# Hybrid Fourier and spatial-gating encoder block with a gated feed-forward layer

A Trainium2 kernel in Tile, and a series of changes to it. Each change is traced through the code, then its result is given.

The kernel keeps activations in SBUF and streams nearly all weights through `weights`, which loads a 1024-column unit and splits it into a `float32r` high part and a remainder, so that `mm3` forms each product from three matmuls. `by_token` accumulates four PSUM banks per pass with tokens on the partitions, and `by_feature` accumulates one bank with features on the partitions; scalar and vector evacuate the banks, and gpsimd shares the work on the evacuated tiles. Most intermediate tiles share tag `s` with 24 slots, weights use three slots each for `raw`, `hi` and `lo`, and PSUM has eight banks under one tag. The framework derives every semaphore from the order of reads and writes in the code, and a slot is reused only after all accesses to its earlier tile. The Fourier part, the spatial gating, `w_out`, the gate and up projections and the down projection follow one another, the last two alternating by group, with `then` hooks placing small jobs between weight units.

## The reference

~~~python
import jax, jax.numpy as jnp
from jax import lax
import numpy as np
D_MODEL = 2048
BATCH = 1
SEQ = 512
DEPTH = 1
MIX_WIDTH = D_MODEL
FOURIER_HEAD_DIM = 128
FOURIER_HEADS = (MIX_WIDTH // 2) // FOURIER_HEAD_DIM
FOURIER_WIDTH = FOURIER_HEADS * FOURIER_HEAD_DIM
GMLP_HEAD_DIM = 128
GMLP_HEADS = (MIX_WIDTH - FOURIER_WIDTH) // GMLP_HEAD_DIM
GMLP_WIDTH = GMLP_HEADS * GMLP_HEAD_DIM
CHUNK = 128
IN_WIDTH = FOURIER_WIDTH + 2 * GMLP_WIDTH
D_FF = (-(-8 * D_MODEL // (3 * 256))) * 256
EPS = 1e-6
kernel_name = "hybrid_fnet_gmlp_encoder_block"
def rmsnorm(x, g):
    xf = x.astype(jnp.float32)
    y = xf * lax.rsqrt(jnp.mean(xf * xf, axis=-1, keepdims=True) + EPS)
    return (y * g.astype(jnp.float32)).astype(x.dtype)
def fourier_mixer(a, w_fourier):
    b, s, _ = a.shape
    a4 = a.reshape(b, s, FOURIER_HEADS, FOURIER_HEAD_DIM).astype(jnp.float32)
    f = jnp.fft.fftn(a4, axes=(1, 3), norm="ortho").real.astype(a.dtype)
    f = jnp.einsum("bshd,hde->bshe", f, w_fourier)
    return f.reshape(b, s, FOURIER_WIDTH)
def spatial_gating_mixer(u, v, g_sgu, w_spatial, b_spatial):
    b, s, _ = v.shape
    v = rmsnorm(v, g_sgu)
    v5 = v.reshape(b, s // CHUNK, CHUNK, GMLP_HEADS, GMLP_HEAD_DIM)
    sv = jnp.einsum("hpq,bnqhd->bnphd", w_spatial, v5)
    sv = sv + jnp.transpose(b_spatial)[None, None, :, :, None]
    return u * sv.reshape(b, s, GMLP_WIDTH)
def setup_inputs(seed: int = 0) -> dict:
    key = jax.random.key(seed)
    ks = jax.random.split(key, 16)
    f32 = jnp.float32
    L = DEPTH
    x = jax.random.normal(ks[0], (BATCH, SEQ, D_MODEL), f32)
    norm_mix = 1.0 + 0.02 * jax.random.normal(ks[1], (L, D_MODEL), f32)
    w_in = jax.random.normal(ks[2], (L, D_MODEL, IN_WIDTH), f32) * D_MODEL ** -0.5
    w_fourier = jax.random.normal(ks[3], (L, FOURIER_HEADS, FOURIER_HEAD_DIM, FOURIER_HEAD_DIM), f32) * FOURIER_HEAD_DIM ** -0.5
    sgu_norm = 1.0 + 0.02 * jax.random.normal(ks[4], (L, GMLP_WIDTH), f32)
    w_spatial = jax.random.normal(ks[5], (L, GMLP_HEADS, CHUNK, CHUNK), f32) * CHUNK ** -0.5
    b_spatial = 1.0 + 0.02 * jax.random.normal(ks[6], (L, GMLP_HEADS, CHUNK), f32)
    w_out = jax.random.normal(ks[7], (L, MIX_WIDTH, D_MODEL), f32) * MIX_WIDTH ** -0.5
    norm_ffn = 1.0 + 0.02 * jax.random.normal(ks[8], (L, D_MODEL), f32)
    w_gate = jax.random.normal(ks[9], (L, D_MODEL, D_FF), f32) * D_MODEL ** -0.5
    w_up = jax.random.normal(ks[10], (L, D_MODEL, D_FF), f32) * D_MODEL ** -0.5
    w_down = jax.random.normal(ks[11], (L, D_FF, D_MODEL), f32) * D_FF ** -0.5
    norm_final = 1.0 + 0.02 * jax.random.normal(ks[12], (D_MODEL,), f32)
    return {"x": x, "norm_mix": norm_mix, "w_in": w_in, "w_fourier": w_fourier,
            "sgu_norm": sgu_norm, "w_spatial": w_spatial, "b_spatial": b_spatial,
            "w_out": w_out, "norm_ffn": norm_ffn, "w_gate": w_gate, "w_up": w_up,
            "w_down": w_down, "norm_final": norm_final}
def reference(x, norm_mix, w_in, w_fourier, sgu_norm, w_spatial, b_spatial, w_out,
              norm_ffn, w_gate, w_up, w_down, norm_final):
    for l in range(DEPTH):
        h = rmsnorm(x, norm_mix[l])
        z = h @ w_in[l]
        a = z[..., :FOURIER_WIDTH]
        uv = jax.nn.gelu(z[..., FOURIER_WIDTH:])
        u = uv[..., :GMLP_WIDTH]
        v = uv[..., GMLP_WIDTH:]
        y_f = fourier_mixer(a, w_fourier[l])
        y_g = spatial_gating_mixer(u, v, sgu_norm[l], w_spatial[l], b_spatial[l])
        x = x + jnp.concatenate([y_f, y_g], axis=-1) @ w_out[l]
        h2 = rmsnorm(x, norm_ffn[l])
        x = x + (jax.nn.silu(h2 @ w_gate[l]) * (h2 @ w_up[l])) @ w_down[l]
    return rmsnorm(x, norm_final)
_drawn_inputs = setup_inputs
def setup_inputs(seed=0):
    import zlib
    import numpy as np
    out = dict(_drawn_inputs(seed))
    spreads = {}
    factors = {'norm_mix': 3.354,
     'sgu_norm': 24.09,
     'b_spatial': 22.946,
     'norm_ffn': 13.978,
     'norm_final': 8.474}
    for name, (base, spread) in spreads.items():
        noise = np.random.default_rng([zlib.crc32(name.encode()), seed]).standard_normal(out[name].shape)
        drawn = base * np.exp(spread * noise) if base else spread * noise
        out[name] = __import__('jax').numpy.asarray(drawn.astype(out[name].dtype))
    for name, factor in factors.items():
        out[name] = (out[name] * factor).astype(out[name].dtype)
    return out
~~~

## The kernel

This version passes the check below.

~~~python
import math
from contextlib import ExitStack
import numpy as np
import concourse.bass as bass
import concourse.tile as tile
from concourse import mybir
from concourse._compat import with_exitstack
F32 = mybir.dt.float32
F32R = mybir.dt.float32r
BF16 = mybir.dt.bfloat16
AF = mybir.ActivationFunctionType
ALU = mybir.AluOpType
P = 128
D = 2048
S = 512
KT = D // P
NT = S // P
HEADS = 8
GW = HEADS * P
DFF = 5632
FT = DFF // P
EPS = 1e-6
U = 1024
GATE_AT = 2
GELU_C = math.sqrt(2.0 / math.pi)
GROUPS = [4] * 10 + [2, 2]
@with_exitstack
def encoder_block(ctx, tc, a, out):
    nc = tc.nc
    mm = nc.tensor.matmul
    const = ctx.enter_context(tc.tile_pool(name="const", bufs=1))
    wpool = ctx.enter_context(tc.tile_pool(name="w", bufs=3))
    hpool = ctx.enter_context(tc.tile_pool(name="h", bufs=2 * KT))
    spool = ctx.enter_context(tc.tile_pool(name="s", bufs=24))
    small = ctx.enter_context(tc.tile_pool(name="small", bufs=2))
    psum = ctx.enter_context(tc.tile_pool(name="ps", bufs=8, space=bass.MemoryType.PSUM))
    def bank(name):
        return psum.tile([P, S], F32, tag="ps", name=name)
    def slot(name, dtype=F32, shape=(P, U)):
        return spool.tile(list(shape), dtype, tag="s", name=name)
    def htile(name):
        return hpool.tile([P, S], F32R, tag="h", name=name)
    def weights(src, name, pieces=1):
        raw = wpool.tile([P, U], F32, tag="raw", name=f"raw_{name}")
        hi = wpool.tile([P, U], F32R, tag="hi", name=f"hi_{name}")
        lo = wpool.tile([P, U], F32R, tag="lo", name=f"lo_{name}")
        for i in range(pieces):
            c = slice(i * U // pieces, (i + 1) * U // pieces)
            nc.sync.dma_start(raw[:, c], src[:, c])
            nc.scalar.copy(hi[:, c], raw[:, c])
            nc.vector.tensor_sub(lo[:, c], raw[:, c], hi[:, c])
        return hi, lo
    def mm3(ps, lhs, rhs, first, last):
        mm(ps, lhs[0], rhs[0], start=first, stop=False)
        mm(ps, lhs[0], rhs[1], start=False, stop=False)
        mm(ps, lhs[1], rhs[0], start=False, stop=last)
    g_mix = const.tile([P, KT], F32, name="g_mix")
    nc.scalar.dma_start(g_mix, a["norm_mix"])
    ones = const.tile([P, P], F32, name="ones")
    nc.vector.memset(ones, 1.0)
    ident = const.tile([P, P], F32, name="ident")
    eps = const.tile([P, 1], F32, name="eps")
    nc.vector.memset(eps, EPS)
    g_sgu = const.tile([P, HEADS], F32, name="g_sgu")
    g_ffn = const.tile([P, KT], F32, name="g_ffn")
    def rsqrt(dst, ssq, scale, shape, name):
        n = shape[1]
        if n == S:
            w, x = slot(f"rsq_{name}", F32, (P, 2, S)), slot(f"rst_{name}", F32, (P, S))
            var, r, t = w[:, 0, :], w[:, 1, :], x
        else:
            w = small.tile([P, 3 * n], F32, tag=f"rsq{n}", name=f"rsq_{name}")
            var, r, t = w[:, :n], w[:, n : 2 * n], w[:, 2 * n :]
        nc.vector.tensor_scalar(var, ssq, scale, EPS, op0=ALU.mult, op1=ALU.add)
        nc.scalar.activation(t, var, AF.Sqrt)
        nc.vector.reciprocal(r, t)
        nc.vector.tensor_mul(t, r, r)
        nc.vector.tensor_mul(t, t, var)
        nc.vector.tensor_scalar(t, t, -0.5, 1.5, op0=ALU.mult, op1=ALU.add)
        nc.vector.tensor_mul(dst, r, t)
    hT = []
    acc = slot("acc", F32, (P, S))
    xrs = {}
    def load_h(k):
        if k % 2 == 0:
            xrs[k // 2] = slot(f"xr{k}", F32, (P, 2, S))
            if k:
                nc.scalar.dma_start(xrs[k // 2], a["xT"][k // 2])
            else:
                for j in range(2):
                    nc.scalar.dma_start(xrs[0][:, j, :], a["xT"][0][:, j, :])
        xr = xrs[k // 2][:, k % 2, :]
        hi, lo = htile(f"hhi{k}"), htile(f"hlo{k}")
        g = g_mix[:, k : k + 1]
        nc.scalar.mul(hi, xr, g)
        nc.vector.scalar_tensor_tensor(lo, xr, g, hi, op0=ALU.mult, op1=ALU.subtract)
        hT.append((hi, lo))
        if k == 0:
            nc.scalar.activation(acc, xr, AF.Square)
        else:
            sq = slot(f"sq{k}", F32, (P, S))
            nc.scalar.activation(sq, xr, AF.Square)
            nc.gpsimd.tensor_tensor(out=acc, in0=acc, in1=sq, op=ALU.add)
    def by_token(pss, units, nk, lhs, name, per_k=None, then=()):
        then = dict(then)
        for kk in range(nk // 2):
            hi, lo = weights(units[kk], f"{name}_{kk}", 2 if per_k is not None and kk == 0 else 1)
            for j in range(2):
                k = 2 * kk + j
                if per_k is not None:
                    per_k(k)
                h = lhs(k)
                c = slice(j * S, (j + 1) * S)
                for m in range(NT):
                    t = slice(m * P, (m + 1) * P)
                    mm3(pss[m], (h[0][:, t], h[1][:, t]), (hi[:, c], lo[:, c]), k == 0, k == nk - 1)
            for work in then.get(kk, ()):
                work()
    def by_feature(ps, units, nk, rhs, name):
        per = U // P
        for kk in range(nk // per):
            hi, lo = weights(units[kk], f"{name}_{kk}")
            for j in range(per):
                k = kk * per + j
                c = slice(j * P, (j + 1) * P)
                mm3(ps, (hi[:, c], lo[:, c]), rhs(k), k == 0, k == nk - 1)
    def split(src, dst):
        nc.scalar.copy(dst[0], src)
        nc.vector.tensor_sub(dst[1], src, dst[0])
    def pair(name, width=U):
        if width == U:
            return slot(name + "_hi", F32R), slot(name + "_lo", F32R)
        t = slot(name, F32R, (P, 2, S))
        return t[:, 0, :], t[:, 1, :]
    rstd = const.tile([P, NT], F32, name="rstd")
    rstdB = const.tile([P, S], F32, name="rstdB")
    yf = []
    def fourier_evacuate(pss, n, scaled):
        at = slot(f"a{n}a", F32, (P, 2, S)), slot(f"a{n}b", F32, (P, 2, S))
        av = [at[m // 2][:, m % 2, :] for m in range(NT)]
        for m in range(NT):
            if scaled:
                nc.scalar.mul(av[m], pss[m], rstd[:, m : m + 1])
            else:
                nc.scalar.copy(av[m], pss[m])
        return av
    cls, cs, X = [None, None], [None, None], {}
    def fourier_classes(av, n, scaled):
        if not scaled:
            for m in range(NT):
                nc.vector.tensor_scalar_mul(av[m], av[m], rstd[:, m : m + 1])
        tmp = slot(f"at{n}", F32, (P, 2, S))
        e, o = tmp[:, 0, :], tmp[:, 1, :]
        c = slot(f"ac{n}a", F32, (P, 2, S)), slot(f"ac{n}b", F32, (P, 2, S))
        u, v, y0, y2 = c[0][:, 0, :], c[0][:, 1, :], c[1][:, 0, :], c[1][:, 1, :]
        nc.vector.tensor_sub(u, av[0], av[2])
        nc.vector.tensor_sub(v, av[1], av[3])
        nc.vector.tensor_add(e, av[0], av[2])
        nc.vector.tensor_add(o, av[1], av[3])
        nc.vector.tensor_add(y0, e, o)
        nc.vector.tensor_sub(y2, e, o)
        cls[n] = []
        for i, y in enumerate((u, v, y0, y2)):
            p = pair(f"cls{n}_{i}", S)
            split(y, p)
            cls[n].append(p)
    def both(x, c):
        return x[0][:, c], x[1][:, c]
    def head_columns(h):
        return slice((h % 4) * P, (h % 4 + 1) * P)
    def fourier_tokens(h):
        u, v, y0, y2 = (both(x, head_columns(h)) for x in cls[h // 4])
        ps = bank(f"dft{h}")
        b = ps.rearrange("p (b c) -> p b c", c=P)[:, 0::3, :]
        for i, (st, lo_) in enumerate(((u, 0), (v, 256))):
            mm3(b, st, both(par["tab"], slice(lo_, lo_ + 256)), i == 0, i == 1)
        b = ps.rearrange("p (b c) -> p b c", c=64)[:, 2::3, :]
        mm3(b, y2, both(par["tab"], slice(640, 768)), True, True)
        mm3(ps[:, 192:320], y0, both(par["tab"], slice(512, 640)), True, True)
        X[h] = pair(f"X{h}", S)
        split(ps, X[h])
    def fourier_features(h):
        c = head_columns(h)
        E, O = bank(f"E{h}"), bank(f"O{h}")
        mm3(E[:, :258], both(cs[h // 4][0], c), both(X[h], slice(0, 258)), True, True)
        mm3(O[:, :256], both(cs[h // 4][1], c), both(X[h], slice(256, 512)), True, True)
        w = slot(f"ey{h}", F32, (P, 2, S))
        Es, y = w[:, 0, :], w[:, 1, :]
        nc.scalar.copy(Es[:, :258], E[:, :258])
        for sign, op in ((1, ALU.add), (-1, ALU.subtract)):
            d = y[:, 1::4] if sign > 0 else y[:, 511::-4]
            nc.vector.tensor_tensor(d, Es[:, 0:128], O[:, 128:256], op=op)
            d = y[:, 2:256:4] if sign > 0 else y[:, 510:256:-4]
            nc.vector.tensor_tensor(d, Es[:, 128:192], O[:, 64:128], op=op)
            d = y[:, 4:256:4] if sign > 0 else y[:, 508:256:-4]
            nc.vector.tensor_tensor(d, Es[:, 193:256], O[:, 1:64], op=op)
        nc.vector.tensor_copy(y[:, 0::256], Es[:, 192:257:64])
        Y = pair(f"yf{h}", S)
        split(y, Y)
        yf.append(Y)
    par = {}
    def load_tables():
        par["tab"], par["wf"] = slot("tab"), slot("wf")
        nc.scalar.dma_start(par["tab"], a["tables"])
        nc.scalar.dma_start(par["wf"], a["w_fourier"])
    def split_tables():
        for k in ("tab", "wf"):
            raw, par[k] = par[k], pair(k + "s")
            split(raw, par[k])
    def fourier_weights(n):
        cs[n] = []
        for i in range(2):
            ps = bank(f"cs{n}_{i}")
            w = both(par["wf"], slice(n * S, (n + 1) * S))
            mm3(ps, both(par["tab"], slice(768 + i * P, 896 + i * P)), w, True, True)
            p = pair(f"csw{n}_{i}", S)
            split(ps, p)
            cs[n].append(p)
    def token_squares():
        ps = bank("ssq")
        for m in range(NT):
            mm(ps[:, m : m + 1], acc[:, m * P : (m + 1) * P], ones[:, 0:1], start=True, stop=True)
        rsqrt(rstd, ps[:, :NT], 1.0 / D, [P, NT], "mix")
    def token_squares_everywhere():
        ps = bank("ssqB")
        mm(ps, ones, acc, start=True, stop=True)
        rsqrt(rstdB, ps, 1.0 / D, [P, S], "mixB")
    def load_small():
        nc.scalar.dma_start(ident, a["ident"])
        nc.scalar.dma_start(g_sgu, a["sgu_norm"])
        nc.scalar.dma_start(g_ffn, a["norm_ffn"])
    def load_spatial():
        par["wsp"], par["bB"] = slot("wsp"), slot("bB")
        nc.scalar.dma_start(par["wsp"], a["w_spatial"])
        nc.scalar.dma_start(par["bB"], a["b_spatial"].partition_broadcast(P))
    def split_spatial():
        raw, par["wsp"] = par["wsp"], pair("wsps")
        split(raw, par["wsp"])
    pss = [bank(f"a0_{m}") for m in range(NT)]
    by_token(pss, a["w_a"][0], KT, lambda k: hT[k], "a0", load_h, {5: [load_tables], 6: [load_small]})
    av0 = fourier_evacuate(pss, 0, False)
    pss = [bank(f"a1_{m}") for m in range(NT)]
    by_token(
        pss,
        a["w_a"][1],
        KT,
        lambda k: hT[k],
        "a1",
        then={
            1: [token_squares, split_tables],
            3: [lambda: fourier_classes(av0, 0, False)],
            5: [lambda: fourier_weights(0)],
            6: [lambda: fourier_weights(1)],
        },
    )
    av1 = fourier_evacuate(pss, 1, True)
    fourier_classes(av1, 1, True)
    def gelu2(z, s, dst):
        nc.vector.tensor_scalar(s, s, GELU_C * 0.044715, GELU_C, op0=ALU.mult, op1=ALU.add)
        nc.gpsimd.tensor_tensor(out=s, in0=s, in1=z, op=ALU.mult)
        nc.scalar.activation(s, s, AF.Tanh)
        nc.vector.scalar_tensor_tensor(dst, s, 1.0, z, op0=ALU.add, op1=ALU.mult)
    v2 = [slot(f"v2_{m}") for m in range(NT)]
    vss = const.tile([P, NT, 2], F32, name="vss")
    def tokens(h):
        return lambda: fourier_tokens(h)
    def features(h):
        return lambda: fourier_features(h)
    thens = (
        {0: [tokens(0)], **{h: [tokens(h), features(h - 1)] for h in range(1, HEADS)}},
        {0: [features(HEADS - 1), load_spatial], 2: [token_squares_everywhere], 4: [split_spatial]},
    )
    for n in range(2):
        pss = [bank(f"v{n}_{m}") for m in range(NT)]
        by_token(pss, a["w_v"][n], KT, lambda k: hT[k], f"v{n}", then=thens[n])
        for m in range(NT):
            t = slot(f"vt{n}_{m}", F32, (P, 2, S))
            z, s = t[:, 0, :], t[:, 1, :]
            nc.scalar.mul(z, pss[m], rstd[:, m : m + 1])
            nc.scalar.activation(s, z, AF.Square)
            d = v2[m][:, n * S : (n + 1) * S]
            gelu2(z, s, d)
            nc.scalar.activation(s, d, AF.Square, accum_out=vss[:, m, n : n + 1])
    vsum = const.tile([P, NT], F32, name="vsum")
    nc.vector.tensor_add(vsum, vss[:, :, 0], vss[:, :, 1])
    vr = const.tile([P, NT], F32, name="vr")
    rsqrt(vr, vsum, 0.25 / GW, [P, NT], "sgu")
    nc.vector.tensor_scalar_mul(vr, vr, 0.5)
    vn = []
    for m in range(NT):
        hi, lo = pair(f"vn{m}")
        nc.scalar.mul(hi, v2[m], vr[:, m : m + 1])
        nc.vector.scalar_tensor_tensor(lo, v2[m], vr[:, m : m + 1], hi, op0=ALU.mult, op1=ALU.subtract)
        vn.append((hi, lo))
    sv = [t.rearrange("p (a b) -> p a b", b=S) for t in v2]
    def spatial(h):
        ps = bank(f"sv{h}")
        c = slice(h * P, (h + 1) * P)
        for n in range(NT):
            mm3(ps[:, n * P : (n + 1) * P], both(vn[n], c), both(par["wsp"], c), True, True)
        b = par["bB"][:, c].unsqueeze(1).to_broadcast([P, NT, P])
        nc.vector.scalar_tensor_tensor(
            sv[h // 2][:, h % 2, :].rearrange("p (n c) -> p n c", c=P),
            ps.rearrange("p (n c) -> p n c", c=P),
            g_sgu[:, h : h + 1],
            b,
            op0=ALU.mult,
            op1=ALU.add,
        )
    yg = []
    us = []
    def gate(h):
        z = us[h]
        nc.vector.scalar_tensor_tensor(z, z, 0.5, sv[h // 2][:, h % 2, :], op0=ALU.mult, op1=ALU.mult)
        Y = pair(f"yg{h}", S)
        split(z, Y)
        yg.append(Y)
    for h in range(HEADS):
        ps = bank(f"u{h}")
        by_feature(ps, a["w_u"][h], KT, lambda k: hT[k], f"u{h}")
        t = slot(f"ut{h}", F32, (P, 2, S))
        z, s = t[:, 0, :], t[:, 1, :]
        nc.vector.tensor_mul(z, ps, rstdB)
        nc.scalar.activation(s, z, AF.Square)
        gelu2(z, s, z)
        us.append(z)
        if h == GATE_AT:
            for i in range(HEADS):
                spatial(i)
            for i in range(h):
                gate(i)
        if h >= GATE_AT:
            gate(h)
    mix = yf + yg
    x2 = [[slot(f"x2_{m}_{i}") for i in range(2)] for m in range(NT)]
    for m in range(NT):
        for i in range(2):
            nc.sync.dma_start(x2[m][i], a["x"][m * P : (m + 1) * P, i * U : (i + 1) * U])
    def x2c(m, n):
        return x2[m][n // 2][:, (n % 2) * S : (n % 2 + 1) * S]
    xss = const.tile([P, NT, 4], F32, name="xss")
    h2 = []
    def transposes(n):
        for i in range(4):
            c = 4 * n + i
            ps = bank(f"xt{c}")
            for m in range(NT):
                nc.tensor.transpose(ps[:, m * P : (m + 1) * P], x2c(m, n)[:, i * P : (i + 1) * P], ident)
            hi, lo = htile(f"h2hi{c}"), htile(f"h2lo{c}")
            g = g_ffn[:, c : c + 1]
            nc.scalar.mul(hi, ps, g)
            nc.vector.scalar_tensor_tensor(lo, ps, g, hi, op0=ALU.mult, op1=ALU.subtract)
            h2.append((hi, lo))
    def squares(m, n, dst):
        j = small.tile([P, S], BF16, tag="sq", bufs=1, name=f"xsq{m}_{n}")
        nc.scalar.activation(j, x2c(m, n), AF.Square, accum_out=dst)
    for n in range(4):
        pss = [bank(f"o{n}_{m}") for m in range(NT)]
        by_token(pss, a["w_out"][n], KT, lambda k: mix[k], f"o{n}")
        for m in range(NT):
            nc.vector.tensor_add(x2c(m, n), pss[m], x2c(m, n))
            squares(m, n, xss[:, m, n : n + 1])
        transposes(n)
    xs = const.tile([P, NT], F32, name="xs")
    nc.vector.tensor_reduce(xs, xss, axis=mybir.AxisListType.X, op=ALU.add)
    rstd2 = const.tile([P, NT], F32, name="rstd2")
    rsqrt(rstd2, xs, 1.0 / D, [P, NT], "ffn")
    rg = const.tile([P, S], F32, name="rg")
    ru = const.tile([P, S], F32, name="ru")
    def ffn_scales():
        ps = bank("rstd2B")
        for m in range(NT):
            dg = small.tile([P, P], F32, tag="dg", name=f"dg{m}")
            nc.vector.tensor_scalar_mul(dg, ident, rstd2[:, m : m + 1])
            mm(ps[:, m * P : (m + 1) * P], ones, dg, start=True, stop=True)
        nc.vector.tensor_copy(rg, ps)
        nc.vector.tensor_scalar_mul(ru, rg, 0.5)
    gB = [slot(f"gB{i}") for i in range(2)]
    for i in range(2):
        nc.scalar.dma_start(gB[i], a["norm_final"][:, i * U : (i + 1) * U].partition_broadcast(P))
    fss = const.tile([P, NT, 4], F32, name="fss")
    act = [None] * FT
    def gate_up(f):
        pg, pu = bank(f"g{f}"), bank(f"up{f}")
        by_feature(pg, a["w_gate"][f], KT, lambda k: h2[k], f"g{f}")
        if f == 0:
            ffn_scales()
        t = slot(f"ft{f}", F32, (P, 2, S))
        z, s = t[:, 0, :], t[:, 1, :]
        nc.vector.tensor_mul(z, pg, rg)
        nc.scalar.activation(s, z, AF.Tanh, scale=0.5)
        nc.vector.scalar_tensor_tensor(z, s, 1.0, z, op0=ALU.add, op1=ALU.mult)
        by_feature(pu, a["w_up"][f], KT, lambda k: h2[k], f"up{f}")
        nc.vector.tensor_mul(s, pu, ru)
        nc.gpsimd.tensor_tensor(out=z, in0=z, in1=s, op=ALU.mult)
        act[f] = pair(f"act{f}", S)
        split(z, act[f])
    def down_units(f0, size, n):
        return [weights(a["w_down"][(f0 + 2 * j) // 2][n], f"d{f0}_{n}_{j}") for j in range(size // 2)]
    def down(f0, size, m, n, units, ps):
        for j in range(size):
            hi, lo = units[j // 2]
            c = slice((j % 2) * S, (j % 2 + 1) * S)
            t = slice(m * P, (m + 1) * P)
            mm3(ps, both(act[f0 + j], t), (hi[:, c], lo[:, c]), j == 0, j == size - 1)
        nc.vector.tensor_add(x2c(m, n), ps, x2c(m, n))
    done = 0
    f0 = 0
    for i, size in enumerate(GROUPS[:-1]):
        ahead = f0 + size + 1 if i + 2 < len(GROUPS) else FT
        while done < ahead:
            gate_up(done)
            done += 1
        for n in range(4):
            units = down_units(f0, size, n)
            for m in range(NT):
                down(f0, size, m, n, units, bank(f"d{f0}_{m}_{n}"))
        f0 += size
    size = GROUPS[-1]
    fr = const.tile([P, NT], F32, name="fr")
    fs = const.tile([P, NT], F32, name="fs")
    units = []
    for n in range(4):
        raw = wpool.tile([P, U], F32, tag="raw", name=f"raw_l{n}")
        nc.sync.dma_start(raw, a["w_down"][f0 // 2][n])
        p = pair(f"dl{n}")
        split(raw, p)
        units.append([p])
    for m in range(NT):
        o = [slot(f"o{m}_{i}") for i in range(2)]
        oc = [o[n // 2][:, (n % 2) * S : (n % 2 + 1) * S] for n in range(4)]
        for n in range(4):
            down(f0, size, m, n, units[n], bank(f"d{f0}_{m}_{n}"))
            squares(m, n, fss[:, m, n : n + 1])
            nc.vector.tensor_mul(oc[n], x2c(m, n), gB[n // 2][:, (n % 2) * S : (n % 2 + 1) * S])
        r = fr[:, m : m + 1]
        nc.vector.tensor_reduce(fs[:, m : m + 1], fss[:, m, :], axis=mybir.AxisListType.X, op=ALU.add)
        rsqrt(r, fs[:, m : m + 1], 1.0 / D, [P, 1], f"fin{m}")
        for n in range(4):
            if n % 2:
                nc.scalar.mul(oc[n], oc[n], r)
            else:
                nc.vector.tensor_scalar_mul(oc[n], oc[n], r)
            if n % 2:
                i = n // 2
                nc.sync.dma_start(out[m * P : (m + 1) * P, i * U : (i + 1) * U], o[i])
def tables():
    p = np.arange(P)[:, None]
    def cs(k):
        x = 2.0 * np.pi * ((p * np.asarray(k)[None, :]) % S) / S
        return np.cos(x), np.sin(x)
    c1, s1 = cs(4 * np.arange(128) + 1)
    c2, s2 = cs(4 * np.arange(64) + 2)
    c0, _ = cs(4 * np.arange(65))
    _, s0 = cs(4 * np.arange(1, 64))
    x = 2.0 * np.pi * ((p * np.arange(P)[None, :]) % P) / P
    cols = [c1, -s1, -s1, -c1, c0, -s0, c2, -s2, np.cos(x) / 256.0, np.sin(x) / 256.0]
    return np.ascontiguousarray(np.concatenate(cols, axis=1).astype(np.float32))
def lay_out(inputs):
    i = {k: np.asarray(v) for k, v in inputs.items()}
    per = U // P
    def rows(w):
        k, n = w.shape
        w = w.reshape(k // 256, 2, P, n // S, S)
        return w.transpose(3, 0, 2, 1, 4).reshape(n // S, k // 256, P, U)
    def cols(w):
        k, n = w.shape
        w = w.reshape(k // U, per, P, n // P, P)
        return w.transpose(3, 0, 2, 1, 4).reshape(n // P, k // U, P, U)
    w_in = i["w_in"][0]
    a = {
        "x": i["x"][0],
        "xT": i["x"][0].T.reshape(KT // 2, 2, P, S).transpose(0, 2, 1, 3),
        "norm_mix": i["norm_mix"][0].reshape(KT, P).T,
        "w_a": rows(w_in[:, :GW]),
        "w_u": cols(w_in[:, GW : 2 * GW]),
        "w_v": rows(w_in[:, 2 * GW :]),
        "w_fourier": i["w_fourier"][0].transpose(1, 0, 2).reshape(P, GW),
        "sgu_norm": i["sgu_norm"][0].reshape(HEADS, P).T,
        "w_spatial": i["w_spatial"][0].transpose(2, 0, 1).reshape(P, GW),
        "b_spatial": i["b_spatial"].reshape(1, GW),
        "w_out": rows(i["w_out"][0]),
        "norm_ffn": i["norm_ffn"][0].reshape(KT, P).T,
        "w_gate": cols(i["w_gate"][0]),
        "w_up": cols(i["w_up"][0]),
        "w_down": rows(i["w_down"][0]).transpose(1, 0, 2, 3),
        "norm_final": i["norm_final"].reshape(1, D),
        "tables": tables(),
        "ident": np.eye(P, dtype=np.float32),
    }
    return {k: np.ascontiguousarray(v) for k, v in a.items()}
def kernel(**inputs):
    import concourse.bacc as bacc
    from concourse.bass_utils import run_bass_kernel_spmd
    nc = bacc.Bacc("TRN2", target_bir_lowering=False, num_devices=1)
    arrays = {f"in_{k}": v for k, v in lay_out(inputs).items()}
    aps = {
        k[3:]: nc.dram_tensor(k, v.shape, mybir.dt.from_np(v.dtype), kind="ExternalInput").ap()
        for k, v in arrays.items()
    }
    out = nc.dram_tensor("out_dram", (S, D), F32, kind="ExternalOutput").ap()
    with tile.TileContext(nc) as tc:
        encoder_block(tc, aps, out)
    r = run_bass_kernel_spmd(nc, [arrays], core_ids=[0])
    return r.results[0]["out_dram"].reshape(1, S, D)
~~~

## The check

Each version is built for the chip and then run in the instruction-level simulator with its race detector on. The run must end, and the outputs must be finite and agree with the reference within bounds. A version can fail by a data race (a PSUM bank conflict among them), a semaphore race, a deadlock, NaN or inf, wrong values, a read of memory that it has not written, or a refusal by the build. The simulator fills memory that was never written with NaN and refuses most reads of bytes that still belong to an earlier tile. Tile gives a tile its slot at its first write; tiles of one tag take their slots in the order in which the code first writes them, while other ready work may be reordered; a deadlock over slots is found when the kernel is built.

## Change 1, to the kernel above

~~~diff
--- before.py
+++ after.py
@@ -201,8 +201,8 @@
     par = {}
     def load_tables():
         par["tab"], par["wf"] = slot("tab"), slot("wf")
-        nc.scalar.dma_start(par["tab"], a["tables"])
-        nc.scalar.dma_start(par["wf"], a["w_fourier"])
+        nc.sync.dma_start(par["tab"], a["tables"])
+        nc.sync.dma_start(par["wf"], a["w_fourier"])
     def split_tables():
         for k in ("tab", "wf"):
             raw, par[k] = par[k], pair(k + "s")
~~~

The change moves the two loads of `load_tables`, into `par["tab"]` and `par["wf"]`, from the scalar engine's DMA queue to the sync engine's. Two things are to be checked: whether both loads can get their slots of tag `s` without holding up a weight load on which the release of those slots depends, and whether `split_tables` reads each raw tile only after its load has landed.

`load_tables` runs after step 5 of the first `by_token` pass, when `load_h` has been called for `k` 0 to 11. Up to there tag `s` has had `acc`, six `xr` tiles and eleven `sq` tiles, 18 first writes. The two tables are numbers 19 and 20 of `bufs=24`, so they find a slot even if nothing has been released. The weight loads on the same queue use tag `raw` of another pool, whose slots come back through the copy and subtraction in `weights`. Neither table load waits for a release, so neither holds up a weight.

`split_tables` runs after step 1 of the second pass. It keeps the loaded tile as `raw`, and `split(raw, par[k])` reads it with `nc.scalar.copy` and `nc.vector.tensor_sub`. Both reads follow the DMA's write in the code, so they wait on its semaphore. The Trainium skill, "DMA: Bandwidth & Descriptors", states that the full count of 16 means that all data has landed. `fourier_weights` and `fourier_tokens` take the tables only from the split pairs.

Verdict: it passes the check.

Result: the version passed the check.

## Change 2, to the kernel above

~~~diff
--- before.py
+++ after.py
@@ -226,13 +226,13 @@
         mm(ps, ones, acc, start=True, stop=True)
         rsqrt(rstdB, ps, 1.0 / D, [P, S], "mixB")
     def load_small():
-        nc.scalar.dma_start(ident, a["ident"])
-        nc.scalar.dma_start(g_sgu, a["sgu_norm"])
-        nc.scalar.dma_start(g_ffn, a["norm_ffn"])
+        nc.sync.dma_start(ident, a["ident"])
+        nc.sync.dma_start(g_sgu, a["sgu_norm"])
+        nc.sync.dma_start(g_ffn, a["norm_ffn"])
     def load_spatial():
         par["wsp"], par["bB"] = slot("wsp"), slot("bB")
-        nc.scalar.dma_start(par["wsp"], a["w_spatial"])
-        nc.scalar.dma_start(par["bB"], a["b_spatial"].partition_broadcast(P))
+        nc.gpsimd.dma_start(par["wsp"], a["w_spatial"])
+        nc.gpsimd.dma_start(par["bB"], a["b_spatial"].partition_broadcast(P))
     def split_spatial():
         raw, par["wsp"] = par["wsp"], pair("wsps")
         split(raw, par["wsp"])
@@ -268,7 +268,7 @@
         return lambda: fourier_features(h)
     thens = (
         {0: [tokens(0)], **{h: [tokens(h), features(h - 1)] for h in range(1, HEADS)}},
-        {0: [features(HEADS - 1), load_spatial], 2: [token_squares_everywhere], 4: [split_spatial]},
+        {0: [features(HEADS - 1)], 3: [token_squares_everywhere], 4: [load_spatial], 6: [split_spatial]},
     )
     for n in range(2):
         pss = [bank(f"v{n}_{m}") for m in range(NT)]
~~~

The change issues the `load_small` loads on the sync queue and the `load_spatial` loads on the gpsimd queue, and runs `token_squares_everywhere`, `load_spatial` and `split_spatial` later in the second `v` pass. Two things are to be checked: whether the new order of first writes under tag `s` always finds a slot that can be released, and whether `par["wsp"]` and `par["bB"]` are ready before `spatial` reads them.

After step 4 of the second `v` pass, the tiles that later code still reads are `yf0` to `yf7` and `v2_0` to `v2_3`, 12 slots; `acc` was last read at step 3. `wsp` and `bB` make 14, the `wsps` pair 16, and the raw `wsp` then leaves 15. The eight `vn` tiles make 23 and `ut0` makes 24, so `ut1` must wait. `spatial` first writes no tile of tag `s`: it reads `vn`, `wsps` and `bB` and rewrites `v2`. It runs ahead, with `u1` and `u2` in two banks and the `sv` banks rotating through six. Its completion releases `vn`, `wsps` and `bB`, 11 slots, and `ut1` proceeds.

`load_spatial` at step 4 writes both tiles, and `split_spatial` at step 6 reads the raw `wsp`. `spatial` is called only at `h == GATE_AT`, and reads the split pair and `bB`. Each read follows its DMA in the code and waits for that load's completion. The `load_small` tiles lie in `const`, need no slot of tag `s`, and are written before `spatial` and `transposes` read them.

Verdict: it passes the check.

Result: the version passed the check.

## Change 3, to the kernel above

~~~diff
--- before.py
+++ after.py
@@ -71,24 +71,24 @@
         else:
             w = small.tile([P, 3 * n], F32, tag=f"rsq{n}", name=f"rsq_{name}")
             var, r, t = w[:, :n], w[:, n : 2 * n], w[:, 2 * n :]
+        nc.scalar.activation(t, ssq, AF.Sqrt, bias=eps, scale=scale)
         nc.vector.tensor_scalar(var, ssq, scale, EPS, op0=ALU.mult, op1=ALU.add)
-        nc.scalar.activation(t, var, AF.Sqrt)
         nc.vector.reciprocal(r, t)
-        nc.vector.tensor_mul(t, r, r)
-        nc.vector.tensor_mul(t, t, var)
-        nc.vector.tensor_scalar(t, t, -0.5, 1.5, op0=ALU.mult, op1=ALU.add)
-        nc.vector.tensor_mul(dst, r, t)
+        nc.vector.tensor_mul(var, var, r)
+        nc.vector.tensor_add(var, var, t)
+        nc.vector.reciprocal(r, var)
+        nc.vector.tensor_scalar_mul(dst, r, 2.0)
     hT = []
     acc = slot("acc", F32, (P, S))
-    xrs = {}
+    xrs = {0: slot("xr0", F32, (P, 2, S))}
+    for j in range(2):
+        nc.sync.dma_start(xrs[0][:, j, :], a["xT"][0][:, j, :])
+        if j == 0:
+            nc.scalar.dma_start(g_mix, a["norm_mix"])
     def load_h(k):
-        if k % 2 == 0:
+        if k % 2 == 0 and k:
             xrs[k // 2] = slot(f"xr{k}", F32, (P, 2, S))
-            if k:
-                nc.scalar.dma_start(xrs[k // 2], a["xT"][k // 2])
-            else:
-                for j in range(2):
-                    nc.scalar.dma_start(xrs[0][:, j, :], a["xT"][0][:, j, :])
+            nc.sync.dma_start(xrs[k // 2], a["xT"][k // 2])
         xr = xrs[k // 2][:, k % 2, :]
         hi, lo = htile(f"hhi{k}"), htile(f"hlo{k}")
         g = g_mix[:, k : k + 1]
~~~

The change rewrites the refinement in `rsqrt` around a Sqrt activation taking `eps` and `scale`, issues the first `xr` loads early and all of them on the sync queue, and loads `g_mix` again. Two things are to be checked: whether the new sequence over `t`, `var` and `r` yields the reciprocal square root in `dst`, and whether `load_h` reads `xrs` and `g_mix` only after their loads.

The activation gives `t` = sqrt(scale·ssq + EPS), and `tensor_scalar` gives `var`, the value under that root. `r` becomes 1/`t`, `var` becomes var/t and then t + var/t, and the second reciprocal times 2.0 puts 2/(t + var/t) in `dst`. That is one Heron step: a relative error δ in `t` shrinks to about δ²/2. The three operands never overlap. In `token_squares` scalar and vector both read `ssq` in PSUM. The Trainium skill, "PSUM — Partial Sum Buffer", says that even two reads of one bank collide, but the framework serializes the accesses of two engines to one bank of one tile.

Both halves of `xrs[0]` are loaded before any call of `load_h`, and of the even `k`, `k % 2 == 0 and k` skips only 0. Every later even `k` loads its own tile before reading it. `xr14` follows `acc`, seven `xr`, thirteen `sq` and two tables, so it is first write 24 of 24 and no `xr` load waits for a slot. The two writes of `g_mix` carry the same data, are ordered with each other, and precede its reads.

Verdict: it passes the check.

Result: the version passed the check.

## Change 4, on top of change 3

~~~diff
--- before.py
+++ after.py
@@ -22,6 +22,7 @@
 EPS = 1e-6
 U = 1024
 GATE_AT = 2
+WARM = 9
 GELU_C = math.sqrt(2.0 / math.pi)
 GROUPS = [4] * 10 + [2, 2]
 @with_exitstack
@@ -55,9 +56,11 @@
         mm(ps, lhs[0], rhs[1], start=False, stop=False)
         mm(ps, lhs[1], rhs[0], start=False, stop=last)
     g_mix = const.tile([P, KT], F32, name="g_mix")
-    nc.scalar.dma_start(g_mix, a["norm_mix"])
     ones = const.tile([P, P], F32, name="ones")
     nc.vector.memset(ones, 1.0)
+    ps = bank("warm")
+    for _ in range(WARM):
+        mm(ps[:, :P], ones, ones, start=True, stop=True)
     ident = const.tile([P, P], F32, name="ident")
     eps = const.tile([P, 1], F32, name="eps")
     nc.vector.memset(eps, EPS)
@@ -141,8 +144,10 @@
         for m in range(NT):
             if scaled:
                 nc.scalar.mul(av[m], pss[m], rstd[:, m : m + 1])
+            elif m % 2:
+                nc.scalar.copy(av[m], pss[m])
             else:
-                nc.scalar.copy(av[m], pss[m])
+                nc.vector.tensor_copy(av[m], pss[m])
         return av
     cls, cs, X = [None, None], [None, None], {}
     def fourier_classes(av, n, scaled):
@@ -432,7 +437,10 @@
         for n in range(4):
             down(f0, size, m, n, units[n], bank(f"d{f0}_{m}_{n}"))
             squares(m, n, fss[:, m, n : n + 1])
-            nc.vector.tensor_mul(oc[n], x2c(m, n), gB[n // 2][:, (n % 2) * S : (n % 2 + 1) * S])
+            last = m == NT - 1 and n == 3
+            (nc.vector if last else nc.gpsimd).tensor_tensor(
+                out=oc[n], in0=x2c(m, n), in1=gB[n // 2][:, (n % 2) * S : (n % 2 + 1) * S], op=ALU.mult
+            )
         r = fr[:, m : m + 1]
         nc.vector.tensor_reduce(fs[:, m : m + 1], fss[:, m, :], axis=mybir.AxisListType.X, op=ALU.add)
         rsqrt(r, fs[:, m : m + 1], 1.0 / D, [P, 1], f"fin{m}")
@@ -441,9 +449,7 @@
                 nc.scalar.mul(oc[n], oc[n], r)
             else:
                 nc.vector.tensor_scalar_mul(oc[n], oc[n], r)
-            if n % 2:
-                i = n // 2
-                nc.sync.dma_start(out[m * P : (m + 1) * P, i * U : (i + 1) * U], o[i])
+            nc.sync.dma_start(out[m * P : (m + 1) * P, n * S : (n + 1) * S], oc[n])
 def tables():
     p = np.arange(P)[:, None]
     def cs(k):
~~~

The change adds warm-up matmuls into a bank, drops the first `g_mix` load, alternates engines in `fourier_evacuate`, moves most final `gB` products to gpsimd and stores each `oc[n]` separately. Two things are to be checked: whether the never-read bank `warm` is released and leaves later accumulations unaffected, and whether each `oc[n]` is multiplied, scaled and stored in that order across the engines.

Nine matmuls write `ps[:, :P]` of `warm`, reading `ones` after its `memset`. Nothing reads the bank, so its release depends on the last of the nine. `warm`, `a0_0` to `a0_3` and `a1_0` to `a1_2` fill the eight banks, and `a1_3` takes a released one. Each group opens with `start=True`, as at `k == 0`. The Trainium skill, "PSUM — Partial Sum Buffer", states that such a first matmul clears the bank's written bits and overwrites, so the value 128 left by the warm-up enters no sum.

For each `m` and `n`, `down` adds the last product into `x2c(m, n)`, then the product with `gB` writes `oc[n]`. Fifteen of sixteen run on gpsimd, whose operands all lie in SBUF. `rsqrt` then writes `r`, scalar or vector scales `oc[n]` in place, and the store reads it. Each step touches the range that the step before wrote, so semaphores keep the chain in order across engines.

The four stores of a row block cover 4 × 512 = 2048 columns. The remaining `g_mix` load precedes every call of `load_h`.

Verdict: it passes the check.

Result: the version passed the check.

## Change 5, on top of change 4

~~~diff
--- before.py
+++ after.py
@@ -22,13 +22,14 @@
 EPS = 1e-6
 U = 1024
 GATE_AT = 2
-WARM = 9
+WARM = 10
 GELU_C = math.sqrt(2.0 / math.pi)
 GROUPS = [4] * 10 + [2, 2]
 @with_exitstack
 def encoder_block(ctx, tc, a, out):
     nc = tc.nc
     mm = nc.tensor.matmul
+    ctx.enter_context(tc.manual_schedule(engines={mybir.EngineType.SP}))
     const = ctx.enter_context(tc.tile_pool(name="const", bufs=1))
     wpool = ctx.enter_context(tc.tile_pool(name="w", bufs=3))
     hpool = ctx.enter_context(tc.tile_pool(name="h", bufs=2 * KT))
@@ -48,6 +49,8 @@
         for i in range(pieces):
             c = slice(i * U // pieces, (i + 1) * U // pieces)
             nc.sync.dma_start(raw[:, c], src[:, c])
+            if pieces > 1 and i == 0:
+                nc.sync.dma_start(xrs[0][:, 1, :], a["xT"][0][:, 1, :])
             nc.scalar.copy(hi[:, c], raw[:, c])
             nc.vector.tensor_sub(lo[:, c], raw[:, c], hi[:, c])
         return hi, lo
@@ -84,10 +87,8 @@
     hT = []
     acc = slot("acc", F32, (P, S))
     xrs = {0: slot("xr0", F32, (P, 2, S))}
-    for j in range(2):
-        nc.sync.dma_start(xrs[0][:, j, :], a["xT"][0][:, j, :])
-        if j == 0:
-            nc.scalar.dma_start(g_mix, a["norm_mix"])
+    nc.sync.dma_start(xrs[0][:, 0, :], a["xT"][0][:, 0, :])
+    nc.sync.dma_start(g_mix, a["norm_mix"])
     def load_h(k):
         if k % 2 == 0 and k:
             xrs[k // 2] = slot(f"xr{k}", F32, (P, 2, S))
@@ -206,8 +207,8 @@
     par = {}
     def load_tables():
         par["tab"], par["wf"] = slot("tab"), slot("wf")
-        nc.scalar.dma_start(par["tab"], a["tables"])
-        nc.scalar.dma_start(par["wf"], a["w_fourier"])
+        nc.sync.dma_start(par["tab"], a["tables"])
+        nc.sync.dma_start(par["wf"], a["w_fourier"])
     def split_tables():
         for k in ("tab", "wf"):
             raw, par[k] = par[k], pair(k + "s")
@@ -231,13 +232,13 @@
         mm(ps, ones, acc, start=True, stop=True)
         rsqrt(rstdB, ps, 1.0 / D, [P, S], "mixB")
     def load_small():
-        nc.scalar.dma_start(ident, a["ident"])
-        nc.scalar.dma_start(g_sgu, a["sgu_norm"])
-        nc.scalar.dma_start(g_ffn, a["norm_ffn"])
+        nc.sync.dma_start(ident, a["ident"])
+        nc.sync.dma_start(g_sgu, a["sgu_norm"])
+        nc.sync.dma_start(g_ffn, a["norm_ffn"])
     def load_spatial():
         par["wsp"], par["bB"] = slot("wsp"), slot("bB")
-        nc.scalar.dma_start(par["wsp"], a["w_spatial"])
-        nc.scalar.dma_start(par["bB"], a["b_spatial"].partition_broadcast(P))
+        nc.sync.dma_start(par["wsp"], a["w_spatial"])
+        nc.sync.dma_start(par["bB"], a["b_spatial"].partition_broadcast(P))
     def split_spatial():
         raw, par["wsp"] = par["wsp"], pair("wsps")
         split(raw, par["wsp"])
@@ -273,7 +274,7 @@
         return lambda: fourier_features(h)
     thens = (
         {0: [tokens(0)], **{h: [tokens(h), features(h - 1)] for h in range(1, HEADS)}},
-        {0: [features(HEADS - 1), load_spatial], 2: [token_squares_everywhere], 4: [split_spatial]},
+        {0: [features(HEADS - 1)], 3: [token_squares_everywhere], 7: [load_spatial]},
     )
     for n in range(2):
         pss = [bank(f"v{n}_{m}") for m in range(NT)]
@@ -329,6 +330,8 @@
         nc.scalar.activation(s, z, AF.Square)
         gelu2(z, s, z)
         us.append(z)
+        if h == 0:
+            split_spatial()
         if h == GATE_AT:
             for i in range(HEADS):
                 spatial(i)
@@ -338,8 +341,8 @@
             gate(h)
     mix = yf + yg
     x2 = [[slot(f"x2_{m}_{i}") for i in range(2)] for m in range(NT)]
-    for m in range(NT):
-        for i in range(2):
+    def load_x(i):
+        for m in range(NT):
             nc.sync.dma_start(x2[m][i], a["x"][m * P : (m + 1) * P, i * U : (i + 1) * U])
     def x2c(m, n):
         return x2[m][n // 2][:, (n % 2) * S : (n % 2 + 1) * S]
@@ -361,7 +364,7 @@
         nc.scalar.activation(j, x2c(m, n), AF.Square, accum_out=dst)
     for n in range(4):
         pss = [bank(f"o{n}_{m}") for m in range(NT)]
-        by_token(pss, a["w_out"][n], KT, lambda k: mix[k], f"o{n}")
+        by_token(pss, a["w_out"][n], KT, lambda k: mix[k], f"o{n}", then={4: [lambda: load_x(n)]} if n < 2 else {})
         for m in range(NT):
             nc.vector.tensor_add(x2c(m, n), pss[m], x2c(m, n))
             squares(m, n, xss[:, m, n : n + 1])
@@ -382,7 +385,7 @@
         nc.vector.tensor_scalar_mul(ru, rg, 0.5)
     gB = [slot(f"gB{i}") for i in range(2)]
     for i in range(2):
-        nc.scalar.dma_start(gB[i], a["norm_final"][:, i * U : (i + 1) * U].partition_broadcast(P))
+        nc.sync.dma_start(gB[i], a["norm_final"][:, i * U : (i + 1) * U].partition_broadcast(P))
     fss = const.tile([P, NT, 4], F32, name="fss")
     act = [None] * FT
     def gate_up(f):
~~~

The change puts the sync engine under `manual_schedule`, moves the remaining scalar-queue loads there, and shifts `load_spatial`, `split_spatial` and the `x2` loads to later points. Two things are to be checked: whether tag `s` has slots for `wsps` once `vn`, `v2`, `yf`, the raw spatial tiles and `ut0` are live, and whether each `x2` half is loaded before `x2c` reads it.

Once `ut0` is written, tag `s` holds `yf0` to `yf7` (8), `v2_0` to `v2_3` (4), the eight `vn` tiles, the raw `wsp`, `bB` and `ut0`: 23 of 24. Now `split_spatial` runs at `h == 0`, and `pair("wsps")` at width `U` is two slots. `nc.scalar.copy(dst[0], src)` takes the 24th for `wsps_hi`. `nc.vector.tensor_sub(dst[1], src, dst[0])` needs a 25th for `wsps_lo`.

The raw `wsp` and `wsps_hi` are read by that waiting subtraction. `vn` and `bB` wait for `spatial`, whose `mm3` reads the low half. `v2` and `ut0` wait for `gate`, which needs the result of `spatial`. The `yf` tiles stay through four `w_out` passes, which also need `yg`; `yg` comes from `gate` and stands behind `wsps_lo` in the tag's order. Every holder waits for `wsps_lo`, and `wsps_lo` waits for a holder.

`load_x(0)` and `load_x(1)` stand at step 4 of the first two `w_out` passes, before `x2c` reads halves 0 and 1. That place is ordered, but the slot circle stops the build.

Verdict: it deadlocks.

Result: the version deadlocked.

~~~text
DeadlockException: Deadlock detected!
Tile wsps_lo_1787 (needed by I-1789, InstTensorTensor from kernel.py::133) is waiting for a slot of tag 's' of pool 's' (bufs=24); all of that tag's slots are held by bB_1655, ut0_1779, v2_0_830, v2_1_831, v2_2_832, v2_3_833, vn0_hi_1702, vn0_lo_1703, vn1_hi_1706, vn1_lo_1707, vn2_hi_1710, vn2_lo_1711, vn3_hi_1714, vn3_lo_1715, wsp_1654, wsps_hi_1786, yf0_948, yf1_1014, yf2_1080, yf3_1146, yf4_1212, yf5_1278, yf6_1344, yf7_1430.
Tile hi_u4_1_2154 (needed by I-2157, InstTensorCopy from kernel.py::54) is waiting for a slot of tag 'hi' of pool 'w' (bufs=3); all of that tag's slots are held by hi_u3_0_2052, hi_u3_1_2082, hi_u4_0_2124.
[cut]
~~~

## Change 6, on top of change 2

~~~diff
--- before.py
+++ after.py
@@ -201,8 +201,8 @@
     par = {}
     def load_tables():
         par["tab"], par["wf"] = slot("tab"), slot("wf")
-        nc.scalar.dma_start(par["tab"], a["tables"])
-        nc.scalar.dma_start(par["wf"], a["w_fourier"])
+        nc.sync.dma_start(par["tab"], a["tables"])
+        nc.sync.dma_start(par["wf"], a["w_fourier"])
     def split_tables():
         for k in ("tab", "wf"):
             raw, par[k] = par[k], pair(k + "s")
@@ -231,8 +231,8 @@
         nc.sync.dma_start(g_ffn, a["norm_ffn"])
     def load_spatial():
         par["wsp"], par["bB"] = slot("wsp"), slot("bB")
-        nc.gpsimd.dma_start(par["wsp"], a["w_spatial"])
-        nc.gpsimd.dma_start(par["bB"], a["b_spatial"].partition_broadcast(P))
+        nc.sync.dma_start(par["wsp"], a["w_spatial"])
+        nc.sync.dma_start(par["bB"], a["b_spatial"].partition_broadcast(P))
     def split_spatial():
         raw, par["wsp"] = par["wsp"], pair("wsps")
         split(raw, par["wsp"])
@@ -268,7 +268,7 @@
         return lambda: fourier_features(h)
     thens = (
         {0: [tokens(0)], **{h: [tokens(h), features(h - 1)] for h in range(1, HEADS)}},
-        {0: [features(HEADS - 1)], 3: [token_squares_everywhere], 4: [load_spatial], 6: [split_spatial]},
+        {0: [features(HEADS - 1), load_spatial], 2: [token_squares_everywhere], 4: [split_spatial]},
     )
     for n in range(2):
         pss = [bank(f"v{n}_{m}") for m in range(NT)]
~~~

The change puts `load_tables` and `load_spatial` on the sync queue and returns `load_spatial`, `token_squares_everywhere` and `split_spatial` to steps 0, 2 and 4 of the second `v` pass. Two things are to be checked: whether the sync loads can wait for slots of tag `s` without blocking weights that those releases need, and whether `split_tables` and `split_spatial` read only tiles that have landed.

`par["tab"]` and `par["wf"]` follow `acc`, six `xr` and eleven `sq` tiles, so they are first writes 19 and 20 of 24 and wait for nothing. `wsp` and `bB` come after step 0 of the second `v` pass. Tiles with readers still to come are then `acc`, eight `yf` and four `v2`, 13. Every other holder, such as `X7`, `ey7` or a `vt0` tile, has its last reader in `features(7)`, the first `v` epilogue or earlier code. That work uses weights whose loads stand earlier in the code, so a sync queue standing at `wsp` blocks no weight that the release needs.

After the split, `yf`, `v2`, `bB` and the `wsps` pair hold 15; eight `vn` and `ut0` make 24. `ut1` waits for `spatial`, which first writes no tile of tag `s` and can run ahead.

`split_tables` at step 1 of the second `a` pass and `split_spatial` at step 4 of the second `v` pass each read a raw tile that an earlier line loaded. The copy and the subtraction wait for that load's full completion count, so they see landed data.

Verdict: it passes the check.

Result: the version passed the check.

## Change 7, on top of change 4

~~~diff
--- before.py
+++ after.py
@@ -437,10 +437,7 @@
         for n in range(4):
             down(f0, size, m, n, units[n], bank(f"d{f0}_{m}_{n}"))
             squares(m, n, fss[:, m, n : n + 1])
-            last = m == NT - 1 and n == 3
-            (nc.vector if last else nc.gpsimd).tensor_tensor(
-                out=oc[n], in0=x2c(m, n), in1=gB[n // 2][:, (n % 2) * S : (n % 2 + 1) * S], op=ALU.mult
-            )
+            nc.vector.tensor_mul(oc[n], x2c(m, n), gB[n // 2][:, (n % 2) * S : (n % 2 + 1) * S])
         r = fr[:, m : m + 1]
         nc.vector.tensor_reduce(fs[:, m : m + 1], fss[:, m, :], axis=mybir.AxisListType.X, op=ALU.add)
         rsqrt(r, fs[:, m : m + 1], 1.0 / D, [P, 1], f"fin{m}")
~~~

The change computes every final product of `x2c(m, n)` and `gB` into `oc[n]` with a vector `tensor_mul`, dropping the split between gpsimd and vector. Two things are to be checked: whether each product reads `x2c(m, n)` after `down` has added its last group, and whether `oc[n]` is complete before its scaling by `r` and its store.

`down(f0, size, m, n, units[n], ...)` runs here with `f0` = 42 and `size` = 2 and ends in `nc.vector.tensor_add(x2c(m, n), ps, x2c(m, n))`. The eleven earlier groups, covering feature tiles 0 to 41, added into the same range in the loop above. `squares` and the new `nc.vector.tensor_mul(oc[n], x2c(m, n), ...)` stand after the call. The product reads the range that the addition writes, so the framework puts a semaphore between the two although both run on vector. All sixteen products therefore read finished sums. `gB` was loaded before the feed-forward loop, and that read waits on its DMA.

`oc[n]` has one product writer, then one in-place scaling, then one store. The scaling is on scalar for odd `n` and on vector for even `n`, and reads both `oc[n]` and `r`; `r` comes from `rsqrt` over all four columns of `fss`. The store of `n * S : (n + 1) * S` reads the same 512 columns that the scaling wrote. Both links are reads after writes of the same bytes, so product, scaling and store stay in that order.

Verdict: it passes the check.

Result: the version passed the check.

## Change 8, on top of change 4

~~~diff
--- before.py
+++ after.py
@@ -22,13 +22,14 @@
 EPS = 1e-6
 U = 1024
 GATE_AT = 2
-WARM = 9
+WARM = 10
 GELU_C = math.sqrt(2.0 / math.pi)
 GROUPS = [4] * 10 + [2, 2]
 @with_exitstack
 def encoder_block(ctx, tc, a, out):
     nc = tc.nc
     mm = nc.tensor.matmul
+    ctx.enter_context(tc.manual_schedule(engines={mybir.EngineType.SP}))
     const = ctx.enter_context(tc.tile_pool(name="const", bufs=1))
     wpool = ctx.enter_context(tc.tile_pool(name="w", bufs=3))
     hpool = ctx.enter_context(tc.tile_pool(name="h", bufs=2 * KT))
@@ -48,6 +49,8 @@
         for i in range(pieces):
             c = slice(i * U // pieces, (i + 1) * U // pieces)
             nc.sync.dma_start(raw[:, c], src[:, c])
+            if pieces > 1 and i == 0:
+                nc.sync.dma_start(xrs[0][:, 1, :], a["xT"][0][:, 1, :])
             nc.scalar.copy(hi[:, c], raw[:, c])
             nc.vector.tensor_sub(lo[:, c], raw[:, c], hi[:, c])
         return hi, lo
@@ -84,10 +87,8 @@
     hT = []
     acc = slot("acc", F32, (P, S))
     xrs = {0: slot("xr0", F32, (P, 2, S))}
-    for j in range(2):
-        nc.sync.dma_start(xrs[0][:, j, :], a["xT"][0][:, j, :])
-        if j == 0:
-            nc.scalar.dma_start(g_mix, a["norm_mix"])
+    nc.sync.dma_start(xrs[0][:, 0, :], a["xT"][0][:, 0, :])
+    nc.sync.dma_start(g_mix, a["norm_mix"])
     def load_h(k):
         if k % 2 == 0 and k:
             xrs[k // 2] = slot(f"xr{k}", F32, (P, 2, S))
@@ -206,8 +207,8 @@
     par = {}
     def load_tables():
         par["tab"], par["wf"] = slot("tab"), slot("wf")
-        nc.scalar.dma_start(par["tab"], a["tables"])
-        nc.scalar.dma_start(par["wf"], a["w_fourier"])
+        nc.sync.dma_start(par["tab"], a["tables"])
+        nc.sync.dma_start(par["wf"], a["w_fourier"])
     def split_tables():
         for k in ("tab", "wf"):
             raw, par[k] = par[k], pair(k + "s")
@@ -231,13 +232,13 @@
         mm(ps, ones, acc, start=True, stop=True)
         rsqrt(rstdB, ps, 1.0 / D, [P, S], "mixB")
     def load_small():
-        nc.scalar.dma_start(ident, a["ident"])
-        nc.scalar.dma_start(g_sgu, a["sgu_norm"])
-        nc.scalar.dma_start(g_ffn, a["norm_ffn"])
+        nc.sync.dma_start(ident, a["ident"])
+        nc.sync.dma_start(g_sgu, a["sgu_norm"])
+        nc.sync.dma_start(g_ffn, a["norm_ffn"])
     def load_spatial():
         par["wsp"], par["bB"] = slot("wsp"), slot("bB")
-        nc.scalar.dma_start(par["wsp"], a["w_spatial"])
-        nc.scalar.dma_start(par["bB"], a["b_spatial"].partition_broadcast(P))
+        nc.gpsimd.dma_start(par["wsp"], a["w_spatial"])
+        nc.gpsimd.dma_start(par["bB"], a["b_spatial"].partition_broadcast(P))
     def split_spatial():
         raw, par["wsp"] = par["wsp"], pair("wsps")
         split(raw, par["wsp"])
@@ -273,7 +274,7 @@
         return lambda: fourier_features(h)
     thens = (
         {0: [tokens(0)], **{h: [tokens(h), features(h - 1)] for h in range(1, HEADS)}},
-        {0: [features(HEADS - 1), load_spatial], 2: [token_squares_everywhere], 4: [split_spatial]},
+        {0: [features(HEADS - 1)], 3: [token_squares_everywhere], 4: [load_spatial], 6: [split_spatial]},
     )
     for n in range(2):
         pss = [bank(f"v{n}_{m}") for m in range(NT)]
@@ -338,8 +339,8 @@
             gate(h)
     mix = yf + yg
     x2 = [[slot(f"x2_{m}_{i}") for i in range(2)] for m in range(NT)]
-    for m in range(NT):
-        for i in range(2):
+    def load_x(i):
+        for m in range(NT):
             nc.sync.dma_start(x2[m][i], a["x"][m * P : (m + 1) * P, i * U : (i + 1) * U])
     def x2c(m, n):
         return x2[m][n // 2][:, (n % 2) * S : (n % 2 + 1) * S]
@@ -361,7 +362,7 @@
         nc.scalar.activation(j, x2c(m, n), AF.Square, accum_out=dst)
     for n in range(4):
         pss = [bank(f"o{n}_{m}") for m in range(NT)]
-        by_token(pss, a["w_out"][n], KT, lambda k: mix[k], f"o{n}")
+        by_token(pss, a["w_out"][n], KT, lambda k: mix[k], f"o{n}", then={4: [lambda: load_x(n)]} if n < 2 else {})
         for m in range(NT):
             nc.vector.tensor_add(x2c(m, n), pss[m], x2c(m, n))
             squares(m, n, xss[:, m, n : n + 1])
@@ -382,7 +383,7 @@
         nc.vector.tensor_scalar_mul(ru, rg, 0.5)
     gB = [slot(f"gB{i}") for i in range(2)]
     for i in range(2):
-        nc.scalar.dma_start(gB[i], a["norm_final"][:, i * U : (i + 1) * U].partition_broadcast(P))
+        nc.sync.dma_start(gB[i], a["norm_final"][:, i * U : (i + 1) * U].partition_broadcast(P))
     fss = const.tile([P, NT, 4], F32, name="fss")
     act = [None] * FT
     def gate_up(f):
~~~

The change puts the sync engine under `manual_schedule`, moves most scalar-queue loads there and `load_spatial` to gpsimd, and delays the spatial steps and `x2` loads. Two things are to be checked: whether the fixed sync order lets every load get its slot of tag `s` from work not queued behind it, and whether `load_spatial` on gpsimd can wait for slots without blocking `gelu2` work that frees them.

In code order the sync queue loads `xr0` half 0, `g_mix`, half of the first weight unit, `xr0` half 1 and the other half, all before `load_h(0)`. `tab` and `wf` are first writes 19 and 20 under `s`, and `xr12` and `xr14` are 21 and 24, so none waits. The next sync loads under `s` are `load_x`: `mix` holds 16 slots, four `x2` tiles make 20, and the second four make 24. The other tiles were last read in `spatial` and `gate`, earlier in the code. `gB` follows the last reads of `mix`. Only `ut1`, and `ut2` behind it, wait on later code, for `spatial`, which needs no sync load beyond the `u2` weights. No load needs one behind it.

After step 4 of the second `v` pass, eight `yf` and four `v2` tiles have later readers, 12 slots, and `wsp` and `bB` make 14. The `vt0` slots are freed by the `gelu2` calls and the closing `Square` activations of the first `v` pass, which precede `load_spatial` in the code. The second pass's `vt1` tiles are first written after `wsp` and `bB`, so their `gelu2` frees nothing that these loads need.

Verdict: it passes the check.

Result: the version passed the check.

## Change 9, on top of change 4

~~~diff
--- before.py
+++ after.py
@@ -56,11 +56,9 @@
         mm(ps, lhs[0], rhs[1], start=False, stop=False)
         mm(ps, lhs[1], rhs[0], start=False, stop=last)
     g_mix = const.tile([P, KT], F32, name="g_mix")
+    nc.scalar.dma_start(g_mix, a["norm_mix"])
     ones = const.tile([P, P], F32, name="ones")
     nc.vector.memset(ones, 1.0)
-    ps = bank("warm")
-    for _ in range(WARM):
-        mm(ps[:, :P], ones, ones, start=True, stop=True)
     ident = const.tile([P, P], F32, name="ident")
     eps = const.tile([P, 1], F32, name="eps")
     nc.vector.memset(eps, EPS)
~~~

The change removes the warm-up matmuls and their bank, and loads `g_mix` on the scalar queue at its allocation as well as between the two `xrs[0]` loads. Two things are to be checked: whether the two writes of `g_mix` are ordered with each other and with its reads in `load_h`, and whether any later code relied on the bank `warm` or on `ps` from that block.

`g_mix` is now written by `nc.scalar.dma_start(g_mix, a["norm_mix"])` at its allocation and again inside the loop that loads `xrs[0]`. Both DMAs carry the same 16 columns into the same `const` tile, which has its own storage. Except between two TensorE instructions, a write after a write to one range of a tile gets an ordering semaphore unless an earlier wait already covers it, so the second load starts after the first has completed. `load_h` is first called inside the first `by_token` pass, after both lines, and its reads `g_mix[:, k : k + 1]` wait for the later write. No read sees a partly loaded tile.

The removed lines wrote only bank `warm`, which no line reads. The function-level name `ps` is next used in the `u` loop, after `ps = bank(f"u{h}")` assigns it; `transposes`, `spatial`, `token_squares` and the other helpers assign their own `ps` or take it as a parameter. `ones` is still set by `nc.vector.memset(ones, 1.0)` for its later readers. With `warm` gone, `a0_0` to `a0_3` and `a1_0` to `a1_3` fill exactly eight banks, and each group opens with `start=True`. `WARM` stays as an unused constant.

Verdict: it passes the check.

Result: the version passed the check.

## Change 10, on top of change 4

~~~diff
--- before.py
+++ after.py
@@ -22,13 +22,14 @@
 EPS = 1e-6
 U = 1024
 GATE_AT = 2
-WARM = 9
+WARM = 10
 GELU_C = math.sqrt(2.0 / math.pi)
 GROUPS = [4] * 10 + [2, 2]
 @with_exitstack
 def encoder_block(ctx, tc, a, out):
     nc = tc.nc
     mm = nc.tensor.matmul
+    ctx.enter_context(tc.manual_schedule(engines={mybir.EngineType.SP}))
     const = ctx.enter_context(tc.tile_pool(name="const", bufs=1))
     wpool = ctx.enter_context(tc.tile_pool(name="w", bufs=3))
     hpool = ctx.enter_context(tc.tile_pool(name="h", bufs=2 * KT))
@@ -48,6 +49,8 @@
         for i in range(pieces):
             c = slice(i * U // pieces, (i + 1) * U // pieces)
             nc.sync.dma_start(raw[:, c], src[:, c])
+            if pieces > 1 and i == 0:
+                nc.sync.dma_start(xrs[0][:, 1, :], a["xT"][0][:, 1, :])
             nc.scalar.copy(hi[:, c], raw[:, c])
             nc.vector.tensor_sub(lo[:, c], raw[:, c], hi[:, c])
         return hi, lo
@@ -84,10 +87,8 @@
     hT = []
     acc = slot("acc", F32, (P, S))
     xrs = {0: slot("xr0", F32, (P, 2, S))}
-    for j in range(2):
-        nc.sync.dma_start(xrs[0][:, j, :], a["xT"][0][:, j, :])
-        if j == 0:
-            nc.scalar.dma_start(g_mix, a["norm_mix"])
+    nc.sync.dma_start(xrs[0][:, 0, :], a["xT"][0][:, 0, :])
+    nc.sync.dma_start(g_mix, a["norm_mix"])
     def load_h(k):
         if k % 2 == 0 and k:
             xrs[k // 2] = slot(f"xr{k}", F32, (P, 2, S))
@@ -206,8 +207,8 @@
     par = {}
     def load_tables():
         par["tab"], par["wf"] = slot("tab"), slot("wf")
-        nc.scalar.dma_start(par["tab"], a["tables"])
-        nc.scalar.dma_start(par["wf"], a["w_fourier"])
+        nc.sync.dma_start(par["tab"], a["tables"])
+        nc.sync.dma_start(par["wf"], a["w_fourier"])
     def split_tables():
         for k in ("tab", "wf"):
             raw, par[k] = par[k], pair(k + "s")
@@ -231,13 +232,13 @@
         mm(ps, ones, acc, start=True, stop=True)
         rsqrt(rstdB, ps, 1.0 / D, [P, S], "mixB")
     def load_small():
-        nc.scalar.dma_start(ident, a["ident"])
-        nc.scalar.dma_start(g_sgu, a["sgu_norm"])
-        nc.scalar.dma_start(g_ffn, a["norm_ffn"])
+        nc.sync.dma_start(ident, a["ident"])
+        nc.sync.dma_start(g_sgu, a["sgu_norm"])
+        nc.sync.dma_start(g_ffn, a["norm_ffn"])
     def load_spatial():
         par["wsp"], par["bB"] = slot("wsp"), slot("bB")
-        nc.scalar.dma_start(par["wsp"], a["w_spatial"])
-        nc.scalar.dma_start(par["bB"], a["b_spatial"].partition_broadcast(P))
+        nc.sync.dma_start(par["wsp"], a["w_spatial"])
+        nc.sync.dma_start(par["bB"], a["b_spatial"].partition_broadcast(P))
     def split_spatial():
         raw, par["wsp"] = par["wsp"], pair("wsps")
         split(raw, par["wsp"])
@@ -338,8 +339,8 @@
             gate(h)
     mix = yf + yg
     x2 = [[slot(f"x2_{m}_{i}") for i in range(2)] for m in range(NT)]
-    for m in range(NT):
-        for i in range(2):
+    def load_x(i):
+        for m in range(NT):
             nc.sync.dma_start(x2[m][i], a["x"][m * P : (m + 1) * P, i * U : (i + 1) * U])
     def x2c(m, n):
         return x2[m][n // 2][:, (n % 2) * S : (n % 2 + 1) * S]
@@ -361,7 +362,7 @@
         nc.scalar.activation(j, x2c(m, n), AF.Square, accum_out=dst)
     for n in range(4):
         pss = [bank(f"o{n}_{m}") for m in range(NT)]
-        by_token(pss, a["w_out"][n], KT, lambda k: mix[k], f"o{n}")
+        by_token(pss, a["w_out"][n], KT, lambda k: mix[k], f"o{n}", then={4: [lambda: load_x(n)]} if n < 2 else {})
         for m in range(NT):
             nc.vector.tensor_add(x2c(m, n), pss[m], x2c(m, n))
             squares(m, n, xss[:, m, n : n + 1])
@@ -382,7 +383,7 @@
         nc.vector.tensor_scalar_mul(ru, rg, 0.5)
     gB = [slot(f"gB{i}") for i in range(2)]
     for i in range(2):
-        nc.scalar.dma_start(gB[i], a["norm_final"][:, i * U : (i + 1) * U].partition_broadcast(P))
+        nc.sync.dma_start(gB[i], a["norm_final"][:, i * U : (i + 1) * U].partition_broadcast(P))
     fss = const.tile([P, NT, 4], F32, name="fss")
     act = [None] * FT
     def gate_up(f):
~~~

The change puts the sync engine under `manual_schedule`, moves the remaining scalar-queue loads there with the spatial steps left in place, and issues the `x2` loads inside the first two `w_out` passes. Two things are to be checked: whether every load in the fixed sync order gets its slot of tag `s` without needing a later sync load, and whether `load_x` fills each `x2` half before `x2c` reads it.

The fixed sync order starts with `xr0` half 0, `g_mix` and the two pieces of the first weight unit with `xr0` half 1 between them. Under tag `s`, `tab` and `wf` are first writes 19 and 20, and `xr14` is number 24. At `wsp` and `bB`, after step 0 of the second `v` pass, 13 tiles have later readers: `acc`, eight `yf`, four `v2`. The other slots are freed by `features(7)`, the first `v` epilogue and earlier code, whose weights were loaded earlier. The split at step 4 leaves 15 held before `vn`; `vn` makes 23 and `ut0` 24. `ut1` waits for `spatial`, which has its `wsps` pair and needs no sync load beyond the `u2` weights. No load waits for one behind it.

`load_x(n)` is called after step 4 of `w_out` pass `n`, for `n` 0 and 1, and fills `x2[m][n]` for all four `m`. `mix` holds 16 slots and all other tiles had their last access in earlier code, so the eight `x2` tiles end at exactly 24; `gB` follows the last reads of `mix`. `x2c(m, n)` uses half `n // 2`: half 0 is read from the end of pass 0 and half 1 from the end of pass 2, each after its load.

Verdict: it passes the check.

Result: the version passed the check.
